# A change to a kernel

A Trainium2 kernel in raw Bass. Each change is traced through the code before it is run; then its result is given, and at the end why.

## The inputs

From the reference program:

~~~python
D_MODEL = 1024
BATCH = 1
SEQ = 256
DEPTH = 2
N_EVEN = (DEPTH + 1) // 2
N_ODD = DEPTH // 2
DIFF_HEADS = 4
DIFF_QK_DIM = 64
DIFF_V_DIM = 2 * DIFF_QK_DIM
ATTN_Q_BLOCK = 128
MOBA_HEADS = 4
MOBA_HEAD_DIM = 128
MOBA_BLOCK = 256
MOBA_TOPK = 3
MOBA_Q_CHUNK = 64
DIFF_QK_W = DIFF_HEADS * 2 * DIFF_QK_DIM
DIFF_V_W = DIFF_HEADS * DIFF_V_DIM
MOBA_W = MOBA_HEADS * MOBA_HEAD_DIM
HY_IN_W = 2 * DIFF_QK_W + DIFF_V_W + 3 * MOBA_W
HY_MIX_W = DIFF_V_W + MOBA_W
GLA_HEADS = 4
GLA_K_W = D_MODEL // 2
GLA_V_W = D_MODEL
GLA_DK = GLA_K_W // GLA_HEADS
GLA_DV = GLA_V_W // GLA_HEADS
GLA_GATE_RANK = 16
GLA_GATE_NORM = 16.0
GLA_CHUNK = 64
GLA_IN_W = 2 * GLA_K_W + 2 * GLA_V_W + GLA_GATE_RANK
D_FF = 4 * D_MODEL
ROPE_THETA = 10000.0
LN_EPS = 1e-5
RMS_EPS = 1e-5
DEEPNORM_ALPHA = (2 * DEPTH) ** 0.25
DEEPNORM_BETA = (8 * DEPTH) ** -0.25
N_MIXERS = 2
N_ATTN_LAYERS = (DEPTH + 1) // 2
N_POOL_LAYERS = DEPTH // 2
GRID_W = 64
EPS = 1e-6
HEAD_DIM = 64
N_KV_HEADS = 4
def setup_inputs(seed=0):
    out = dict(first_inputs(seed))
    for name, value in second_inputs(seed + 1).items():
        if name != "x":
            out[name + "_2"] = value
    return out
def setup_inputs(seed=0):
    import zlib
    import numpy as np
    out = dict(_drawn_inputs(seed))
    spreads = {}
    factors = {'diff_subln': 8.0,
     'gla_b_gate': 8.0,
     'gla_norm': 8.0,
     'attn_norm_2': 3.687,
     'attn_q_gain_2': 8.0,
     'attn_k_gain_2': 7.687,
     'xattn_norm_2': 7.551,
     'mem_norm_2': 5.282,
     'ffn_conv_b_2': 2.941}
    for name, (base, spread) in spreads.items():
        noise = np.random.default_rng([zlib.crc32(name.encode()), seed]).standard_normal(out[name].shape)
        drawn = base * np.exp(spread * noise) if base else spread * noise
        out[name] = jnp.asarray(drawn.astype(out[name].dtype))
    for name, factor in factors.items():
        out[name] = (out[name] * factor).astype(out[name].dtype)
    return out
~~~

## The kernel

This version passes the check below. Parts that the changes do not touch are left out, as marked.

~~~python
from contextlib import ExitStack
import numpy as np
import concourse.bass as bass
from concourse import mybir
from concourse.alu_op_type import AluOpType as ALU
ACT = mybir.ActivationFunctionType
AX = mybir.AxisListType.X
F32 = mybir.dt.float32
F32R = mybir.dt.float32r
BF16 = mybir.dt.bfloat16
U8 = mybir.dt.uint8
P = 128
D = 1024
T = 256
TT = T // P
KT = D // P
# ... lines 17 to 30 left out
CH = 512
# ... lines 32 to 42 left out
C_ROPE_M = C_ROPE_D + 4 * 64
C_ROPE_X = C_ROPE_M + 4 * 128
C_ALL = C_ROPE_X + 4 * 64
A_NAT = 0
HY_P, HY_PT, HY_SQ = 6144, 7168, 8192
SQ_R, SQ_H, SQ_JUNK = 0, 1024, 2048
# ... lines 49 to 55 stand in the diff
PO_M, PO_W = 0, 2048
A_ALL = 9728
class Stage:
    slabs = frees = readies = 0
    def __init__(self, n, evacs, readies=0, prep=4):
        self.s0, self.f0, self.r0 = Stage.slabs, Stage.frees, Stage.readies
# ... lines 62 to 67 left out
def plan():
    Stage.slabs = Stage.frees = Stage.readies = 0
    st = {}
# ... lines 71 to 87 left out
    for i in range(2):
        if i:
            st["kv1"] = Stage(6, 2 + 2, 2, 0)
        st[f"xq{i}"] = Stage(4, 4)
        st[f"xo{i}"] = Stage(4, 0, 2)
# ... lines 93 to 95 left out
    for name, stage in st.items():
        if name in PREPS:
            stage.prep = PREPS.index(name)
# ... lines 99 to 101 left out
PREPS = ["hy_in", "hy_out", "ffn0", "gla", "gla_out", "ffn1", "qkv", "wo", "xq0", "xo0", "conv0", "xq1", "xo1", "conv1"]
# ... lines 103 to 108 left out
def xn_count(name, t=TT - 1):
    return 2 * XNS.index(name) + t + 1
def x_count(name, t=TT - 1):
    return 2 * XS.index(name) + t + 1
def norm_count(name, t=TT - 1):
    return 2 * NORMS.index(name) + t + 1
def at(i, step, k):
    return k if i is None else i * step + k
def build(nc, d):
    st, S = plan()
    out = d["out"]
    with ExitStack() as ctx:
        def sb(name, shape, dt=F32):
            return ctx.enter_context(nc.sbuf_tensor(name, shape, dt))
        def sem(name):
            return ctx.enter_context(nc.semaphore(name))
        wh = sb("wh", [P, RING, SLAB], F32R)
        wl = sb("wl", [P, LOWS, SLAB], F32R)
        raw = nc.alloc_sbuf_tensor_at("raw", [P, LOWS, SLAB], F32, offset=nc.sbuf_base - 4 * LOWS * SLAB)
        xhl = sb("xhl", [P, KT, 2, T], F32R)
# ... lines 129 to 137 stand in the diff
        zero_bf = sb("zero_bf", [P, CH], BF16)
        bfc = sb("bfc", [P, 2 * P], BF16)
        lam = sb("lam", [P, 4])
        subln = sb("subln", [P, 1])
        qkg = sb("qkg", [P, 2, 64])
        ropeg = sb("ropeg", [P, 4, TT, 64])
# ... lines 144 to 158 left out
        pall = ctx.enter_context(nc.psum_tensor("ps", [P, 8, CH], F32))
        ps = [pall[:, i, :] for i in range(8)]
        xh, xl = xhl[:, :, 0, :], xhl[:, :, 1, :]
# ... lines 162 to 164 left out
        def table(col, w):
            return con[:, col:col + TT * w].rearrange("p (t w) -> p t w", t=TT)
# ... lines 167 to 169 left out
        def ar(col, *dims):
            n = int(np.prod(dims))
            v = arena[:, col:col + n]
            if len(dims) == 2:
                v = v.rearrange("p (a b) -> p a b", b=dims[1])
            elif len(dims) == 3:
                v = v.rearrange("p (a b c) -> p a b c", b=dims[1], c=dims[2])
            return v
        xflat = xn[:, :, :].rearrange("p t d -> p (t d)")
        mem = [qk[:, 8:16, :].rearrange("p a b -> p (a b)").rearrange("p (t d) -> p t d", t=TT), ar(XA_K, TT, D)]
        kv_out = ar(KV_OUT, 2, T)
        at_gain = ar(AT_G, 1, D)[:, 0, :]
        qk_hi = qk[:, 8:16, :].rearrange("p a b -> p (a b)")
        wup = qk_hi[:, 0:512]
        hlow = qk_hi[:, 1024:1280]
        kd = xn[:, 0, :].rearrange("p (t n) -> p t n", t=TT)
        maskbf, identbf = bfc[:, 0:P], bfc[:, P:2 * P]
# ... lines 187 to 192 stand in the diff
        def bank2(b):
            return ps[b].rearrange("p (a t) -> p a t", t=T)
        def bank4(b):
            return ps[b].rearrange("p (a t) -> p a t", t=P)
        def halves(b):
            return [pall[:, b:b + 2, k * T:(k + 1) * T] for k in range(2)]
# ... lines 199 to 209 left out
        slab_used = sem("slab_used")
        bank_free = sem("bank_free")
        bank_ready = sem("bank_ready")
        tr_done = sem("tr_done")
        xh_done = sem("xh_done")
# ... lines 215 to 250 left out
        pT_ready = sem("pT_ready")
        pT_copied = sem("pT_copied")
        wT_copied = sem("wT_copied")
        pv_done = sem("pv_done")
        q_sums = sem("q_sums")
        p_norm = sem("p_norm")
        q_copied = sem("q_copied")
# ... lines 258 to 263 stand in the diff
        hid_sq = sem("hid_sq")
        hid_hi = sem("hid_hi")
        hid_lo = sem("hid_lo")
        conv_mid = sem("conv_mid")
        conv_tap = sem("conv_tap")
# ... lines 269 to 293 left out
        fill_done = sem("fill_done")
        kv_stored = sem("kv_stored")
        kv_loaded = sem("kv_loaded")
        last_values = sem("last_values")
# ... lines 298 to 310 left out
        QK_PAIRS = [("gqa", t, j) for t in range(TT) for j in range(4)]
        XA_PAIRS = [("x", t, j) for j in range(2) for t in range(TT)]
        Q_HY, Q_QK = 0, len(HY_PAIRS)
        Q_XA = [Q_QK + len(QK_PAIRS), Q_QK + len(QK_PAIRS) + len(XA_PAIRS)]
        SCALE = {"diff": 64 ** -0.5, "moba": 128 ** -0.5, "gqa": 64 ** -0.5, "x": 256 ** -0.5}
# ... lines 316 to 345 left out
        def _(sp):
            def load(s):
                if s >= LOWS:
                    sp.wait_ge(slab_used, s - LOWS + 1)
# ... lines 350 to 367 left out
        def _(pool):
# ... lines 369 to 375 left out
            def step(ins):
                order[0] += 1
                ins.then_inc(pool_order, 1)
                pool.wait_ge(pool_order, order[0])
# ... lines 380 to 469 left out
            nc.gpsimd.dma_start(xk[:, :, :].rearrange("p (j a) t -> p j (a t)", a=2), kv.rearrange("j p n -> p j n")).then_inc(kv_loaded, 16)
# ... lines 471 to 499 left out
        def _(act):
            order = [0]
            def step(ins):
                order[0] += 1
                ins.then_inc(act_order, 1)
                act.wait_ge(act_order, order[0])
# ... lines 506 to 528 left out
            def copy_low(stage, j, dst, bank, scale=1.0):
                act.wait_ge(slab_used, stage.s0 + j + 1)
                nc.scalar.activation(dst, halves(bank)[1], ACT.Copy, scale=scale).then_inc(q_low, 1)
# ... lines 532 to 630 left out
            def conv(name, l, base, cbase):
# ... lines 632 to 635 left out
                def mid(part, dst, ft, e, i):
                    act.wait_ge(bank_free, at(i, 8, stage.f0 + 4 + e + 1))
                    for a in range(2):
                        f = at(i, 8, ft + a)
                        ins = nc.scalar.activation(dst[:, a, :], u[:, part, a, :], ACT.Identity,
                                                   scale=cw[:, l, 1, bass.ds(f, 1)], bias=cw[:, l, 3, bass.ds(f, 1)])
                    ins.then_inc(conv_mid, 1)
                def group(g, i=None):
# ... lines 644 to 655 left out
                    nc.scalar.activation(u[:, 1], halves(2)[1], ACT.Copy).then_inc(up_low, 1)
                    mid(1, cv[:, g % 2], FT2 + 2 * g, 2 * g + 1, i)
                    split(up + 1 + LOOKAHEAD, i, 12)
                    if g == CV_GROUPS - 1:
                        act.wait_ge(tail_sq, l + 1)
                        nc.scalar.activation(hh[:, g % 2, 0, :], h[:, g % 2, 0:T], ACT.Copy).then_inc(tail_hi, 1)
                        act.wait_ge(hid_sq, base + g + 1)
                        nc.scalar.activation(hh[:, g % 2, 1, :], h[:, g % 2, T:2 * T], ACT.Copy).then_inc(hid_hi, 1)
                    else:
                        act.wait_ge(hid_sq, at(i, 4, base + g + 1))
                        nc.scalar.activation(hh[:, g % 2, :, :].rearrange("p k t -> p (k t)"), h[:, g % 2, :], ACT.Copy).then_inc(hid_hi, 1)
# ... lines 667 to 678 left out
            def half_split(s, h):
                part = slice(h * SLAB // 2, (h + 1) * SLAB // 2)
                act.wait_ge(raw_loaded[s] if h else half_loaded[s], 16)
                nc.scalar.activation(wh[:, s, part], raw[:, s, part], ACT.Copy).then_inc(wh_ready if h else half_hi, 1)
# ... lines 683 to 691 left out
            def copy_nat(c):
                copy_a(g, (c, 2 * c), lambda t: nat[:, t, c * CH:(c + 1) * CH], base=4 if c == 5 else 0,
                       scale={0: SCALE["diff"], 2: SCALE["moba"]}.get(c, 1.0))
# ... lines 695 to 702 left out
            nc.scalar.activation(cw[:, :, :, :].rearrange("p l a j -> p (l a j)"), ps[7][:, 0:16 * FT2], ACT.Copy).then_inc(cw_done, 1)
# ... lines 704 to 708 left out
            def diff_squares(t):
                act.wait_ge(pv_done, Q_HY + 6 * t + 4)
                nc.scalar.activation(ar(HY_SQ, TT, CH)[:, t, :], ps[out_bank("diff", t, 0)][:, :], ACT.Square).then_inc(sq_done, 1)
# ... lines 712 to 729 left out
            act.wait_ge(slab_used, g.s0 + 1)
            nc.scalar.activation(hlow[64:P, :], bank2(2)[64:P, 1, :], ACT.Copy).then_inc(bank_free, 1)
# ... lines 732 to 743 left out
            for t in range(TT):
                act.wait_ge(b_ready, t + 1)
                nc.scalar.activation(ar(GL_B, 4, T)[:, :, t * P:(t + 1) * P], bank4(6 + t), ACT.Copy).then_inc(b_copied, 1)
# ... lines 747 to 763 left out
            for t in range(TT):
                rv = ar(A_NAT, TT, 2048)[:, t, D:2 * D]
                act.wait_ge(bank_free, g.f0 + 4 + 5 + 8)
                nc.scalar.activation(rv, rv, ACT.Silu).then_inc(r_act, 1)
                if t == 0:
                    act.wait_ge(lv_ready, 17)
                    nc.scalar.activation(ar(GL_A01, 4, P), bank4(4), ACT.Copy).then_inc(a01_done, 1)
# ... lines 771 to 791 left out
            def mem_values(c):
                g = st["kv1"]
                for t in range(TT):
                    if t:
                        act.wait_ge(slab_used, g.s0 + 4 + 2 * c)
                    else:
                        act.wait_ge(bank_ready, g.r0 + c + 1)
                    nc.scalar.activation(ar(XA_V, TT, D)[:, t, c * CH:(c + 1) * CH], ps[4 + 2 * c + t][:, :], ACT.Copy)\
                        .then_inc(last_values if c else bank_free, 1)
# ... lines 801 to 811 left out
            for c, (h0, nh) in enumerate(QK_HEADS):
                splits(g, 2 * c, 2 * c + 2)
                copy_a(g, (c, 2 * c), lambda t: nat[:, t, QKV_COLS[c]:QKV_COLS[c] + CH], base=4)
                for t in range(TT):
                    e = 2 * c + t
                    act.wait_ge(bank_free, g.f0 + 4 + e + 1)
# ... lines 818 to 824 left out
            def exps_q(k):
# ... lines 826 to 828 left out
                if k >= 2:
                    act.wait_ge(pT_ready, q - 1)
                sc = score_bank("gqa", k % 2, T)
                for u in range(4):
                    h = 4 * j + u
                    ins = nc.scalar.activation(ar(QK_P, 2, 4, T)[:, k % 2, u, :], sc[:, u // 2, u % 2, :], ACT.Exp, bias=nb[:, t, h:h + 1],
                                               scale=qsc[:, t, 0, h:h + 1], accum_out=rs[:, t, h:h + 1])
# ... lines 836 to 854 left out
            for l in range(2):
                if l == 0:
                    splits(st["wo"], 3, 4)
                    splits(st["fillG"], 0, 1)
                    prep("xq0")
# ... lines 860 to 866 stand in the diff
                    act.wait_ge(nb_ready, q + 1)
                    if k >= 2:
                        act.wait_ge(pT_ready, q - 1)
                    for u in range(2):
                        h = 2 * j + u
# ... lines 872 to 890 stand in the diff
                    splits(st["fillH"], 0, 1)
                else:
                    rms_stats(X, x_ready, x_at("xo1"), (0,))
                    splits(st["xo1"], 1, 3)
                    prep("conv1", base=4, ts=(0,))
# ... lines 896 to 902 left out
                if l == 0:
                    g = st["kv1"]
# ... lines 905 to 908 left out
                    for b in range(4):
                        act.wait_ge(pmix_ready, b + 1)
                        nc.scalar.activation(mix[:, 2 * b:2 * b + 2, :], bank2(4 + b), ACT.Copy).then_inc(pmix_done, 1)
                    splits(g, 2, 3)
                    rms_stats(X, x_ready, x_at("pool"))
                    nc.scalar.activation(lam[:, 0:1], lam[:, 1:2], ACT.Exp, scale=0.0)
# ... lines 915 to 922 left out
            nc.scalar.activation(xn[:, 1, 0:CH], X[:, 1, 0:CH], ACT.Square, scale=D ** -0.5, accum_out=var[:, 1, 0:1])
            act.wait_ge(x_ready, x_count("conv1"))
            nc.scalar.activation(xn[:, 1, CH:D], X[:, 1, CH:D], ACT.Square, scale=D ** -0.5, accum_out=var[:, 1, 1:2]).then_inc(var_ready, 1)
        @block.vector
        def _(dve):
            order = [0]
            def step(ins):
                order[0] += 1
                ins.then_inc(dve_order, 1)
            def sync():
                dve.wait_ge(dve_order, order[0])
# ... lines 934 to 942 left out
            def prep(name, base=0, ts=range(TT)):
                for t in ts:
                    for half in range(2):
                        dve.wait_ge(xh_done, 4 * PREPS.index(name) + 2 * t + half + 1)
                        part = slice(4 * half, 4 * half + 4), slice(t * P, (t + 1) * P)
                        dst, src, hi = xl[:, part[0], part[1]], bank4(tr_bank(t, half, base, name)), xh[:, part[0], part[1]].bitcast(F32)
                        if name == "hy_out" and half == 0:
                            nc.vector.scalar_tensor_tensor(dst, src, subln[:, 0:1], hi, ALU.mult, ALU.subtract).then_inc(bank_free, 1)
                        else:
                            nc.vector.tensor_tensor(dst, src, hi, ALU.subtract).then_inc(bank_free, 1)
            def add_low(k, dst, bank, scale=1.0):
                dve.wait_ge(q_low, k + 1)
                nc.vector.scalar_tensor_tensor(dst, halves(bank)[0], scale, dst, ALU.mult, ALU.add).then_inc(bank_free, 1)
# ... lines 956 to 969 left out
            def mem_prep(l):
                for t in range(TT):
                    for half in range(2):
                        dve.wait_ge(mem_hi, 4 * l + 2 * t + half + 1)
                        part = slice(4 * half, 4 * half + 4), slice(t * P, (t + 1) * P)
                        nc.vector.tensor_tensor(mT[:, part[0], 1, part[1]], bank4(4 + t + 2 * half), mT[:, part[0], 0, part[1]].bitcast(F32),
                                                ALU.subtract).then_inc(mem_lo, 1)
# ... lines 977 to 989 left out
            def ln_scale(kind, l, t):
# ... lines 991 to 993 left out
                nc.vector.scalar_tensor_tensor(X[:, t, :], X[:, t, :], rstd[:, t, 0:1], bb, ALU.mult, ALU.add).then_inc(x_ready, 1)
# ... lines 995 to 1003 left out
            def ln_ffn(l, f):
                w = wait_ffn(st[f"ffn{l}"].s0 + 2 * SQ_GROUPS, f)
                gg, bb = gain(f"ln_ffn_g{l}"), gain(f"ln_ffn_b{l}")
                for t in range(TT):
# ... lines 1008 to 1019 left out
                    nc.vector.scalar_tensor_tensor(X[:, t, :], xn[:, t, :], rstd[:, t, 0:1], bb, ALU.mult, ALU.add).then_inc(x_ready, 1)
            def wait_a(stage):
                def w(c, t):
                    if t == 0:
                        dve.wait_ge(bank_ready, stage.r0 + c + 1)
                    else:
                        dve.wait_ge(slab_used, stage.s0 + 2 * c + 2)
                return w
            def wait_x(stage):
                def w(c, t):
                    if t == 0:
                        dve.wait_ge(bank_ready, stage.r0 + c + 1)
                    else:
                        dve.wait_ge(slab_used, stage.s0 + 3 + c)
                return w
            def wait_ffn(s_end, f):
                def w(c, t):
                    if t == 0:
                        dve.wait_ge(ff_first, f + 1)
                    else:
                        dve.wait_ge(slab_used, s_end)
# ... lines 1041 to 1077 left out
            def softmax(pairs, q0, after, first=None):
                def post(q):
                    kind, t, j = pairs[q - q0]
                    w = width(kind, t)
                    if kind == "diff":
# ... lines 1083 to 1090 left out
                        nc.vector.scalar_tensor_tensor(p[:, 0, 0:w], p[:, 1, 0:w], rr[:, t, c:c + 1], p[:, 0, 0:w],
                                                       ALU.mult, ALU.add).then_inc(diff_w, 1)
                    else:
                        dve.wait_ge(pT_ready, q + 1)
# ... lines 1095 to 1334 left out
            for t in range(TT):
                dve.wait_ge(ln_done, t + 1)
                nc.vector.scalar_tensor_tensor(gg[:, t, :], ps[4 + t][:, :], 0.0, gTmp[:, t, :], ALU.min, ALU.subtract).then_inc(g_ready, 1)
# ... lines 1338 to 1340 left out
            dve.wait_ge(bank_free, g.f0 + 9)
# ... lines 1342 to 1369 left out
            def gla_sums(t):
                dve.wait_ge(sq_done, TT + t + 1)
                nc.vector.tensor_reduce(var[:, t, 0:4], xn[:, t, :].rearrange("p (h w) -> p h w", w=T), AX, ALU.add).then_inc(var_ready, 1)
# ... lines 1373 to 1402 left out
            def head_sums(c, t):
                h0, nh = QK_HEADS[c]
                dve.wait_ge(sq_done, 2 * TT + 2 * c + t + 1)
                nc.vector.tensor_reduce(var[:, t, h0:h0 + nh], ar(QK_SQ, 2, CH)[:, t, 0:64 * nh].rearrange("p (h w) -> p h w", w=64),
                                        AX, ALU.add).then_inc(var_ready, 1)
# ... lines 1408 to 1444 left out
            for c in (1, 2):
# ... lines 1446 to 1449 left out
                for t in range(TT):
                    dve.wait_ge(bank_free, g.f0 + 4 + 2 * c + t + 1)
                    dve.wait_ge(rope_done, 4 + 2 * (c - 1) + t + 1)
                    x, tmp = axial(c, t)
                    nc.vector.tensor_tensor(x, x, tmp, ALU.add).then_inc(rope_done, 1)
# ... lines 1455 to 1472 left out
            def copy_q(k):
                dve.wait_ge(pT_ready, Q_QK + k + 1)
                if k >= 2:
                    dve.wait_ge(tr_done, 4 * PREPS.index("wo") + k // 2)
# ... lines 1477 to 1499 left out
            mem_prep(1)
            residual_rms(st["wo"], "xattn0", "xattn_norm0")
            for l in range(2):
                if l == 0:
                    prep("xq0")
# ... lines 1505 to 1511 stand in the diff
                    nc.vector.tensor_reduce(nb[:, t, 2 * j:2 * j + 2], bank2(k % 2), AX, ALU.max, negate=True).then_inc(nb_ready, 1)
                def turn_x(k):
# ... lines 1514 to 1547 stand in the diff
                if l == 0:
                    residual_rms(st["xo0"], "ffn0", "ffn_norm0")
                    prep("conv0")
                    splits(st["xo0"], 3, 4)
                else:
                    w = wait_x(st["xo1"])
# ... lines 1554 to 1571 left out
                if l:
                    dve.wait_ge(last_down, 1)
                    nc.vector.tensor_tensor(X[:, 1, 0:CH], ps[5][:, :], X[:, 1, 0:CH], ALU.add).then_inc(last_half, 1)
# ... lines 1575 to 1577 left out
                if l == 0:
                    g = st["kv1"]
# ... lines 1580 to 1582 left out
                    for t in range(TT):
                        for c in range(2):
                            cs = slice(c * CH, (c + 1) * CH)
# ... lines 1586 to 1602 left out
        def _(pe):
            def slab(s, i=None, step=0):
                pe.wait_ge(wl_ready, at(i, step, s + 1))
            def prep(src, w, v, base=0, warm=0, ts=range(TT), pairs=None):
                for t in ts:
# ... lines 1608 to 1610 left out
                    for half in range(2):
# ... lines 1612 to 1614 left out
                        ins.then_inc(tr_done, 1)
# ... lines 1616 to 1618 left out
            def chunk_a(stage, c, j, free=None, base=0, between=None, x=(xh, xl)):
                for half in range(2):
# ... lines 1621 to 1626 left out
                    for t, ks in ((0, (0, 1)), (1, (0, 1)), (0, (2, 3)), (1, (2, 3))) if s < 2 else [(t, range(4)) for t in range(TT)]:
                        if s < 2 and (t, ks[0]) == (0, 2):
                            slab(s)
                        if half == 0:
                            pe.wait_ge(bank_free, (stage.f0 if free is None else free) + 2 * c + t + 1)
                        if free is None and c == 0:
                            pe.wait_ge(bank_free, stage.f0 + (4 if half else 2 * t + 1))
# ... lines 1634 to 1642 left out
                    ins.then_inc(slab_used, 1)
                    if between:
                        between(half)
            def project_heads(stage, in_first, in_last=None):
                for t in range(TT):
                    ts = slice(t * P, (t + 1) * P)
                    for half in range(2):
                        for c in range(2):
# ... lines 1651 to 1656 left out
                            for k in range(4):
                                kt = 4 * half + k
                                if t == 0 and c == 0 and k % 2 == 0:
                                    pe.wait_ge(bank_free, stage.f0 + kt // 2 + 1)
# ... lines 1661 to 1663 left out
                            if t:
                                ins.then_inc(slab_used, 1)
# ... lines 1666 to 1669 left out
            def project_out(stage, src, w, v, between=None, first=True):
                if first:
                    prep(src, w, v, ts=(0,))
                for t in range(TT):
                    ts = slice(t * P, (t + 1) * P)
                    for c in range(2):
                        for half in range(2):
# ... lines 1677 to 1682 left out
                            if c == 0:
                                pe.wait_ge(bank_free, stage.f0 + 2 * t + half + 1)
# ... lines 1685 to 1691 left out
                            if t == 1:
                                ins.then_inc(slab_used, 1)
# ... lines 1694 to 1703 left out
            def keys(s, bank, mid=None, late=None):
# ... lines 1705 to 1716 left out
                ins.then_inc(slab_used, 1)
            def fill(gap, k=0, mid=None, late=None):
# ... lines 1719 to 1737 left out
                ins.then_inc(slab_used, 1)
            def slab_up(s, bank, tiles=(0, 1), i=None, step=0, stage=None):
                slab(s, i, step)
                wa, wb = pair(s, T)
                if stage:
                    pe.wait_ge(bank_free, stage.f0 + 2)
                for a in tiles:
                    o = bank2(bank)[:, a, :]
                    cs = slice(a * P, (a + 1) * P)
                    for kt in range(KT):
                        if stage and a == tiles[0] and kt % 4 == 0:
                            pe.wait_ge(xh_done, 4 * stage.prep + 3 + kt // 4)
                        nc.tensor.matmul(o, wa[:, kt, cs], xh[:, kt, :], start=(kt == 0), stop=False)
                        nc.tensor.matmul(o, wb[:, kt, cs], xh[:, kt, :], start=False, stop=False)
                    for kt in range(KT):
                        if stage and a == tiles[0] and kt % 4 == 0:
                            pe.wait_ge(bank_free, stage.f0 + 3 + kt // 4)
                        ins = nc.tensor.matmul(o, wa[:, kt, cs], xl[:, kt, :], start=False, stop=(kt == KT - 1))
                ins.then_inc(slab_used, 1)
            def slab_wide(s, bank, i=None, step=0, stage=None):
                slab(s, i, step)
                wa, wb = pair(s, T)
                if stage:
                    pe.wait_ge(bank_free, stage.f0 + 2)
                for a in range(2):
                    if stage and a:
                        pe.wait_ge(bank_free, stage.f0 + 3)
                    for kt in range(KT):
                        if stage and a == 0 and kt % 4 == 0:
                            pe.wait_ge(xh_done, 4 * stage.prep + 3 + kt // 4)
                        nc.tensor.matmul(ps[bank + a][:, 0:T], wb[:, kt, a * P:(a + 1) * P], xh[:, kt, :], start=(kt == 0), stop=False,
                                         skip_group_check=True)
                for a in range(2):
                    for kt in range(KT):
                        if stage and a == 0 and kt % 4 == 0:
                            pe.wait_ge(bank_free, stage.f0 + 3 + kt // 4)
                        ins = nc.tensor.matmul(ps[bank + a], wa[:, kt, a * P:(a + 1) * P], xhl[:, kt, :, :], start=False, stop=(kt == KT - 1),
                                               skip_group_check=True)
                ins.then_inc(slab_used, 1)
# ... lines 1777 to 1788 left out
            def slab_down(s, par, i=None, step=0):
# ... lines 1790 to 1793 left out
                ins.then_inc(slab_used, 1)
            def ffn(name, base, fills):
                stage = st[name]
                s0 = stage.s0
                def up(g, i=None):
                    if g:
                        pe.wait_ge(bank_free, at(i, TURN // 2, stage.f0 + g + 3))
# ... lines 1801 to 1806 left out
                pe.wait_ge(fill_done, fills)
# ... lines 1808 to 1827 left out
                down_part(s, g % 2, 1, 1).then_inc(slab_used, 1)
                for c in range(2):
                    ins = down_part(s + 1, (g + 1) % 2, 1, c, last=True)
                ins.then_inc(slab_used, 1)
            def conv(name, base):
                stage = st[name]
                s0 = stage.s0
                def up(g, i=None):
                    s = s0 + 3 * g - 1 if g else s0
                    for a in range(2):
                        pe.wait_ge(bank_free, at(i, 8, stage.f0 + 2 * g + a + 3 if g else stage.f0 + 2 + 2 * a))
# ... lines 1839 to 1842 left out
                def last_down_slab():
# ... lines 1844 to 1855 left out
                    down_part(s, par, 1, 1, True).then_inc(slab_used, 1)
# ... lines 1857 to 1873 left out
                def up_by_token():
                    open_up(0, 2)
                    pe.wait_ge(wh_ready, s0 + 2)
                    pe.wait_ge(bank_free, stage.f0 + 2)
# ... lines 1878 to 1888 left out
                    pe.wait_ge(xh_done, 4 * stage.prep + 4)
                    for e in range(2):
                        tile_low(e, 1)
                        pe.wait_ge(bank_free, stage.f0 + 4)
                        for a in range(2):
                            ins = tile_high(e, a, 1)
                        ins.then_inc(slab_used, 1)
                if name == "conv0":
                    open_down(4, 5, 6)
                    up(0)
                    pe.wait_ge(fill_done, 10)
# ... lines 1900 to 1915 left out
            def blocks(base, fills, src, w, v, warm=0, warm_at=0, bank=4, fs=None):
                ea = (base + 1) // 2
                fs = fs or range(len(fills))
                for f in fs:
# ... lines 1920 to 1924 left out
                    for a in range(2):
                        for t in range(TT):
                            ins = nc.tensor.transpose(bank2(bank + f % 4)[:, a, t * P:(t + 1) * P], src(2 * f + a, t), ident)
                    ins.then_inc(blk_T, 1)
            def scores(q, bank, kind, t, j):
                w = width(kind, t)
                ts = slice(t * P, (t + 1) * P)
                both = score_bank(kind, bank, w)
                if kind in ("diff", "moba"):
                    nc.tensor.matmul(bank2(bank)[:, :, ts], identbf, maskbf.unsqueeze(1).to_broadcast([P, 2, P]), start=True, stop=False, skip_group_check=True)
                if kind == "diff":
                    ins = nc.tensor.matmul(both, qk[:, j, ts], key_pairs(kind, j)[:, :, 0:w], start=False, stop=True, skip_group_check=True)
                elif kind == "gqa":
                    for a in range(2):
                        for u in range(2):
                            hs = slice(64 * u, 64 * u + 64)
                            ins = nc.tensor.matmul(both[:, a, u, :], qk[hs, 2 * j + a, ts], qk[hs, 8 + j, :], start=True, stop=True)
                else:
                    for u in range(2):
                        o = bank2(bank)[:, u, 0:w]
                        if kind == "moba":
# ... lines 1946 to 1955 stand in the diff
            def probs_T(q, kind, t, j):
                w = width(kind, t)
                p = ar(pbuf(kind)[0], 2, 2, T)[:, q % 2]
                if kind == "diff":
                    ndiff[0] += 1
# ... lines 1961 to 1963 left out
                for u in range(1 if kind == "diff" else 2):
                    for k in range(w // P):
                        c = u * w + k * P
                        o = ps[ring(kind) + q % 2][:, c:c + P]
                        ins = nc.tensor.transpose(o, p[:, u, k * P:(k + 1) * P], ident)
                ins.then_inc(pT_ready, 1)
            def values(q, kind, t, j, v):
                w = width(kind, t)
                pT = ar(pbuf(kind)[1], 2, CH)[:, q % 2]
# ... lines 1973 to 1975 left out
                if kind == "moba":
                    pe.wait_ge(bank_free, st["hy_in"].f0 + 4 + 12)
                if kind == "moba" and t:
                    pe.wait_ge(moba_free, 1)
                bank = ps[out_bank(kind, t, j)]
                for u in range(1 if kind == "diff" else 2):
# ... lines 1982 to 1986 left out
                    for k in range(n):
                        c = u * w + k * P
                        ins = nc.tensor.matmul(o, pT[:, c:c + P], v[:, k, vc:vc + vw], start=(k == 0), stop=(k == n - 1))
                ins.then_inc(pv_done, 1)
            def probs_q(k):
# ... lines 1992 to 1999 left out
                ins.then_inc(pT_ready, 1)
            def values_q(k, v):
                _, t, j = QK_PAIRS[k]
                pe.wait_ge(q_copied, k + 2)
                if t:
                    pe.wait_ge(bank_free, st["wo"].f0 + 1 + j // 2)
                for b in range(TT):
                    for a in range(2):
                        pT = gqa_pT(k + a).rearrange("p (u b s) -> p u b s", b=TT, s=P)[:, :, b, :]
# ... lines 2009 to 2011 left out
                ins.then_inc(tr_done, 1)
# ... lines 2013 to 2051 left out
            def first_scores(half):
                if half == 0:
                    hy_blocks(range(4, 8))
                    pe.wait_ge(bank_free, st["hy_in"].f0 + 4 + 10)
                    for k in range(2):
                        scores(Q_HY + k, k, *HY_PAIRS[k])
            pe.wait_ge(bank_free, st["hy_in"].f0 + 4 + 8)
# ... lines 2059 to 2074 left out
            pe.wait_ge(bank_free, g.f0 + 5)
            pe.wait_ge(fill_done, 2)
            for t in range(TT):
                nc.tensor.matmul(ps[4 + t][:, :], hlow[:, t * P:(t + 1) * P], wup, start=True, stop=True).then_inc(z_ready, 1)
            slab_wide(g.s0 + 2, 2)
            pe.wait_ge(bank_free, g.f0 + 6)
# ... lines 2081 to 2086 left out
            pe.wait_ge(bank_free, g.f0 + 7)
            slab_wide(g.s0 + 4, 2)
            def level(lv):
# ... lines 2090 to 2092 left out
                if lv == 0:
                    pe.wait_ge(bank_free, g.f0 + 9)
# ... lines 2095 to 2110 left out
            pe.wait_ge(bank_free, g.f0 + 8)
# ... lines 2112 to 2118 left out
            pe.wait_ge(bank_free, g.f0 + 4 + 5 + 8)
# ... lines 2120 to 2142 left out
            for c in range(3):
                if c == 2:
                    qk_blocks(range(2))
                pe.wait_ge(fill_done, 5 + min(c, 1))
                chunk_a(st["qkv"], c, 2 * c, base=4)
            pe.wait_ge(bank_free, st["qkv"].f0 + 4 + 4)
# ... lines 2149 to 2171 left out
            pe.wait_ge(fill_done, 8)
# ... lines 2173 to 2181 left out
            def last_pairs(at):
# ... lines 2183 to 2191 left out
                if at == (1, 0, 1):
                    pe.wait_ge(bank_free, st["wo"].f0 + 4)
                    mem_prep(1)
            project_out(st["wo"], None, None, None, last_pairs, first=False)
            for l in range(2):
# ... lines 2197 to 2200 left out
                def scores_x(k):
                    scores(Q_XA[l] + k, k % 2, *XA_PAIRS[k])
                def probs_x(k):
                    pe.wait_ge(x_norm, len(XA_PAIRS) * l + k + 1)
                    p = ar(XA_P, 2, 2, T)[:, k % 2]
                    for u in range(2):
                        for b in range(TT):
                            c = u * T + b * P
# ... lines 2209 to 2216 stand in the diff
                    for h in range(2 * j, 2 * j + 2):
# ... lines 2218 to 2230 stand in the diff
                scores_x(0)
                scores_x(1)
                slab_wide(g.s0 + 3, 6)
                probs_x(0)
                probs_x(1)
                scores_x(2)
# ... lines 2237 to 2247 left out
                if l == 0:
                    for j in range(2):
                        keys(st["kv1"].s0 + j, j)
# ... lines 2251 to 2254 left out
                    for ct in range(KT):
                        for t in range(TT):
                            lo, hi = (0, P + POOL_REACH) if t == 0 else (P - POOL_REACH, T)
                            ins = nc.tensor.matmul(bank2(4 + ct // 2)[:, ct % 2, lo:hi], xn[:, t, ct * P:(ct + 1) * P],
# ... lines 2259 to 2262 left out
                    pe.wait_ge(bank_free, st["kv1"].f0 + 2)
# ... lines 2264 to 2279 left out
def constants():
# ... lines 2281 to 2286 left out
    def axial():
        row = np.repeat(np.arange(T // 64, dtype=f), 64)
        col = np.tile(np.arange(64, dtype=f), T // 64)
# ... lines 2290 to 2407 left out
~~~

## The check

Each version is built for the chip and then run in the instruction-level simulator with its race detector on. The run must end, and the outputs must be finite and agree with the reference within bounds. A version can fail by a data race, a semaphore race, a deadlock, NaN or inf, wrong values, a read of memory that it has not written, or a refusal by the build. The simulator fills memory that was never written with NaN and refuses most reads of bytes that still belong to an earlier tile. The race detector takes semaphore waits and drains, with what follows from them, as order. Queue order serves between TensorE's matmuls and transposes, except in the row-tile case below; on another engine it does not order a compute instruction's write after an earlier compute instruction's read, whatever the distance. It also counts as data races, when nothing orders them, two engines on one PSUM bank and 32-partition quadrant, reads included; two matmuls from different row tiles of one tiling mode into one bank and quadrant; and two Pool instructions in which different Q7 cores both read or both write the same 16 partitions, the cores being counted from each operand's start partition. A wait on an engine's compute instruction covers its earlier compute instructions. Most reads of SBUF or PSUM bytes last written under another tensor's name are refused, padding included.

## Change 1, to the kernel above

~~~diff
--- before.py
+++ after.py
@@ -49,7 +49,7 @@
 CV_G, CV_V, CV_S, CV_H, CV_U = 0, 1024, 2048, 3072, 4096
 GL_G, GL_B, GL_Z, GL_ATT, GL_A01 = 4096, 5120, 6144, 8192, 9216
 QK_SQ, QK_TMP, QK_P, QK_PT = 3072, 4096, 3072, 4096
-XA_P, XA_PT, XA_K, XA_V = 0, 1024, 5632, 7680
+XA_P, XA_PT, XA_KH, XA_PL, XA_K, XA_V = 0, 1024, 2048, 4096, 5632, 7680
 FF_HH, FF_HL = 7680, 8704
 AT_G = 4096
 KV_OUT = 5120
@@ -129,9 +129,17 @@
         mT = sb("mT", [P, KT, 2, T], F32R)
         X = sb("X", [P, TT, D])
         xn = sb("xn", [P, TT, D])
+        v_hi = nc.alloc_sbuf_tensor_at("v_hi", [P, TT, D], F32R, offset=nc.sbuf_base - 4 * TT * D)
         arena = sb("arena", [P, A_ALL])
         hh, hl = [nc.alloc_sbuf_tensor_at(name, [P, 2, 2, T], F32R, offset=nc.sbuf_base - 4 * (A_ALL - col)) for name, col in (("hh", FF_HH), ("hl", FF_HL))]
+        def rounded(name, shape, col):
+            return nc.alloc_sbuf_tensor_at(name, shape, F32R, offset=nc.sbuf_base - 4 * (A_ALL - col))
+        k_hi, k_lo = rounded("k_hi", [P, KT, T], XA_KH), rounded("k_lo", [P, 2 + KT, T], KV_OUT)
+        p_hi, p_lo = rounded("p_hi", [P, 2, CH], XA_PT), rounded("p_lo", [P, 2, CH], XA_PL)
+        v_lo = rounded("v_lo", [P, TT, D], XA_V)
         qk = sb("qk", [P, 16, T])
+        q_hi = nc.alloc_sbuf_tensor_at("q_hi", [P, KT, T], F32R, offset=nc.sbuf_base - 4 * 16 * T)
+        q_lo = nc.alloc_sbuf_tensor_at("q_lo", [P, KT, T], F32R, offset=nc.sbuf_base - 4 * 8 * T)
         gains = sb("gains", [P, 2, D])
         con = sb("con", [P, C_ALL])
         lvmask = sb("lvmask", [P, 8 * P], U8)
@@ -187,6 +195,10 @@
         lam_in = ar(HY_PT, 4, 64)
         xk = ar(XA_K, KT, T)
         mix = qk[:, 0:8, :]
+        def k_piece(l, j):
+            return kv_out if (l, j) == (1, 0) else xk[:, 2 * j:2 * j + 2, :]
+        def k_low(l, j):
+            return k_lo[:, 0:2, :] if (l, j) == (1, 0) else k_lo[:, 2 * j + 2:2 * j + 4, :]
         cw_rows = qk[0:2 * FT2, 0:4, :].rearrange("p a b -> p (a b)").rearrange("p (l a f) -> p l a f", l=2, f=P)
         gE = xflat.rearrange("p (e h t) -> p e h t", e=2, t=T)
         gTmp = xflat[:, 1024:2048].rearrange("p (t n) -> p t n", t=TT)
@@ -258,6 +270,11 @@
         x_sums = sem("x_sums")
         x_norm = sem("x_norm")
         x_copied = sem("x_copied")
+        k_high = sem("k_high")
+        k_split = sem("k_split")
+        v_high = sem("v_high")
+        v_split = sem("v_split")
+        p_high = sem("p_high")
         sq_done = sem("sq_done")
         up_low = sem("up_low")
         q_low = sem("q_low")
@@ -860,7 +877,27 @@
                     fill_out("G")
                 g = st[f"xq{l}"]
                 def queries(j):
-                    copy_low(g, j, qk[:, 2 * j:2 * j + 2, :], 2 * j, SCALE["x"])
+                    act.wait_ge(slab_used, g.s0 + j + 1)
+                    nc.scalar.activation(q_hi[:, 2 * j:2 * j + 2, :], halves(2 * j)[0], ACT.Copy, scale=SCALE["x"]).then_inc(q_low, 1)
+                def key_hi(j):
+                    if l == 0:
+                        act.wait_ge(kv_loaded, 16)
+                    elif j < 2:
+                        act.wait_ge(fill_done, 9 + j)
+                    else:
+                        act.wait_ge(bank_free, st["kv1"].f0 + j - 1)
+                    nc.scalar.activation(k_hi[:, 2 * j:2 * j + 2, :], k_piece(l, j), ACT.Copy).then_inc(k_high, 1)
+                def value_hi(t):
+                    if l == 0:
+                        act.wait_ge(fill_done, 8)
+                    else:
+                        act.wait_ge(last_values, t + 1)
+                    nc.scalar.activation(v_hi[:, t, :], ar(XA_V, TT, D)[:, t, :], ACT.Copy).then_inc(v_high, 1)
+                def probs_hi(k):
+                    act.wait_ge(pT_ready, Q_XA[l] + k + 1)
+                    if k >= 2:
+                        act.wait_ge(tr_done, 4 * PREPS.index(f"xo{l}") + 2)
+                    nc.scalar.activation(p_hi[:, k % 2, :], ps[2 + k % 2][:, :], ACT.Copy).then_inc(p_high, 1)
                 def exps_x(k):
                     _, t, j = XA_PAIRS[k]
                     q = Q_XA[l] + k
@@ -872,19 +909,33 @@
                         ins = nc.scalar.activation(ar(XA_P, 2, 2, T)[:, q % 2, u, :], bank2(k % 2)[:, u, :], ACT.Exp,
                                                    bias=nb[:, t, h:h + 1], accum_out=rs[:, t, h:h + 1])
                     ins.then_inc(exp_done, 1)
+                def heads_hi(h):
+                    act.wait_ge(tr_done, 4 * PREPS.index(f"xo{l}") + h + 1)
+                    nc.scalar.activation(xh[:, 2 * h:2 * h + 2, :], bank2(4 + h), ACT.Copy).then_inc(xh_done, 1)
                 for j in range(3):
                     splits(g, j, j + 1)
+                    if j < 2:
+                        key_hi(2 * j)
+                        key_hi(2 * j + 1)
+                    else:
+                        value_hi(0)
                     queries(j)
                 splits(g, 3, 4)
                 exps_x(0)
                 exps_x(1)
+                value_hi(1)
                 queries(3)
+                probs_hi(0)
+                probs_hi(1)
                 splits(st[f"xo{l}"], 0, 1)
                 exps_x(2)
                 exps_x(3)
-                for h in range(4):
-                    act.wait_ge(tr_done, 4 * PREPS.index(f"xo{l}") + h + 1)
-                    nc.scalar.activation(xh[:, 2 * h:2 * h + 2, :], bank2(4 + h), ACT.Copy).then_inc(xh_done, 1)
+                heads_hi(0)
+                probs_hi(2)
+                heads_hi(1)
+                probs_hi(3)
+                heads_hi(2)
+                heads_hi(3)
                 if l == 0:
                     splits_stats(st["xo0"], "xo0")
                     splits(st["xo0"], 3, 4)
@@ -1505,7 +1556,18 @@
                     splits(st["wo"], 3, 4)
                     splits(st["fillG"], 0, 1)
                 def queries(j):
-                    add_low(4 + 4 * l + j, qk[:, 2 * j:2 * j + 2, :], 2 * j, SCALE["x"])
+                    high, rest = q_hi[:, 2 * j:2 * j + 2, :].bitcast(F32), qk[:, 8 + 2 * j:10 + 2 * j, :]
+                    dve.wait_ge(q_low, 4 + 4 * l + j + 1)
+                    step(nc.vector.scalar_tensor_tensor(rest, halves(2 * j)[0], SCALE["x"], high, ALU.mult, ALU.subtract))
+                    sync()
+                    nc.vector.scalar_tensor_tensor(q_lo[:, 2 * j:2 * j + 2, :], halves(2 * j)[1], SCALE["x"], rest, ALU.mult, ALU.add)\
+                        .then_inc(bank_free, 1)
+                def key_lo(j):
+                    dve.wait_ge(k_high, 4 * l + j + 1)
+                    nc.vector.tensor_tensor(k_low(l, j), k_piece(l, j), k_hi[:, 2 * j:2 * j + 2, :].bitcast(F32), ALU.subtract).then_inc(k_split, 1)
+                def value_lo(t):
+                    dve.wait_ge(v_high, 2 * l + t + 1)
+                    nc.vector.tensor_tensor(v_lo[:, t, :], ar(XA_V, TT, D)[:, t, :], v_hi[:, t, :].bitcast(F32), ALU.subtract).then_inc(v_split, 1)
                 def most_x(k):
                     _, t, j = XA_PAIRS[k]
                     dve.wait_ge(scores_ready, Q_XA[l] + k + 1)
@@ -1514,34 +1576,38 @@
                     _, t, j = XA_PAIRS[k]
                     dve.wait_ge(exp_done, Q_XA[l] + k + 1)
                     nc.vector.reciprocal(rr[:, t, 2 * j:2 * j + 2], rs[:, t, 2 * j:2 * j + 2]).then_inc(x_sums, 1)
-                def copy_x(k):
-                    dve.wait_ge(pT_ready, Q_XA[l] + k + 1)
-                    if k >= 2:
-                        dve.wait_ge(tr_done, 4 * PREPS.index(f"xo{l}") + 2)
-                    nc.vector.tensor_copy(ar(XA_PT, 2, CH)[:, k % 2, :], ps[2 + k % 2][:, :]).then_inc(x_copied, 1)
+                def probs_lo(k):
+                    dve.wait_ge(p_high, 4 * l + k + 1)
+                    nc.vector.tensor_tensor(p_lo[:, k % 2, :], ps[2 + k % 2][:, :], p_hi[:, k % 2, :].bitcast(F32), ALU.subtract).then_inc(x_copied, 1)
                 def low_x(h):
                     dve.wait_ge(xh_done, 4 * PREPS.index(f"xo{l}") + h + 1)
                     rows = slice(2 * h, 2 * h + 2)
                     nc.vector.tensor_tensor(xl[:, rows, :], bank2(4 + h), xh[:, rows, :].bitcast(F32), ALU.subtract).then_inc(bank_free, 1)
                 for j in range(3):
                     splits(st[f"xq{l}"], j, j + 1)
+                    if j < 2:
+                        key_lo(2 * j)
+                        key_lo(2 * j + 1)
+                    else:
+                        value_lo(0)
                     queries(j)
                 most_x(0)
                 most_x(1)
                 turn_x(0)
                 splits(st[f"xq{l}"], 3, 4)
                 turn_x(1)
+                value_lo(1)
                 queries(3)
-                copy_x(0)
-                copy_x(1)
+                probs_lo(0)
+                probs_lo(1)
                 most_x(2)
                 most_x(3)
                 turn_x(2)
                 turn_x(3)
                 low_x(0)
-                copy_x(2)
+                probs_lo(2)
                 low_x(1)
-                copy_x(3)
+                probs_lo(3)
                 splits(st[f"xo{l}"], 0, 1)
                 low_x(2)
                 low_x(3)
@@ -1946,10 +2012,14 @@
                             ins = nc.tensor.matmul(o, qk[:, 8 + 2 * j + u, ts], qk[:, 12 + 2 * j + u, 0:w], start=False, stop=True, skip_group_check=True)
                         else:
                             pe.wait_ge(bank_free, st[f"xq{int(q >= Q_XA[1])}"].f0 + 4 + 2 * j + u + 1)
+                            l = int(q >= Q_XA[1])
+                            pe.wait_ge(k_split, 4 * l + 2 * j + u + 1)
                             for k in range(2):
                                 b = 2 * (2 * j + u) + k
-                                kb = kv_out[:, b, :] if q >= Q_XA[1] and b < 2 else xk[:, b, :]
-                                ins = nc.tensor.matmul(o, qk[:, b, ts], kb, start=(k == 0), stop=(k == 1))
+                                kl = k_low(l, 2 * j + u)[:, k, :]
+                                nc.tensor.matmul(o, q_hi[:, b, ts], k_hi[:, b, :], start=(k == 0), stop=False)
+                                nc.tensor.matmul(o, q_hi[:, b, ts], kl, start=False, stop=False)
+                                ins = nc.tensor.matmul(o, q_lo[:, b, ts], k_hi[:, b, :], start=False, stop=(k == 1))
                 ins.then_inc(scores_ready, 1)
             ndiff = [0]
             copied = [0, 0]
@@ -2209,8 +2279,7 @@
                             ins = nc.tensor.transpose(ps[2 + k % 2][:, c:c + P], p[:, u, b * P:(b + 1) * P], ident)
                     ins.then_inc(pT_ready, 1)
                 def values_x(j):
-                    v = ar(XA_V, TT, D)
-                    pT = ar(XA_PT, 2, CH)
+                    pe.wait_ge(v_split, TT * l + TT)
                     pe.wait_ge(x_copied, len(XA_PAIRS) * l + 2 * j + 2)
                     if j == 0:
                         pe.wait_ge(bank_free, g.f0 + 4 + 3)
@@ -2218,13 +2287,14 @@
                         for e in range(2):
                             o = bank2(4 + h)[:, e, :].rearrange("p (t s) -> p t s", s=P)
                             for b in range(TT):
-                                c = (h % 2) * T + b * P
-                                ins = nc.tensor.matmul(o, v[:, b, h * T + e * P:h * T + (e + 1) * P], pT[:, :, c:c + P], start=(b == 0), stop=(b == TT - 1))
+                                c, vs = (h % 2) * T + b * P, slice(h * T + e * P, h * T + (e + 1) * P)
+                                nc.tensor.matmul(o, v_hi[:, b, vs], p_hi[:, :, c:c + P], start=(b == 0), stop=False)
+                                nc.tensor.matmul(o, v_hi[:, b, vs], p_lo[:, :, c:c + P], start=False, stop=False)
+                                ins = nc.tensor.matmul(o, v_lo[:, b, vs], p_hi[:, :, c:c + P], start=False, stop=(b == TT - 1))
                         ins.then_inc(tr_done, 1)
                 for j in range(3):
                     slab_wide(g.s0 + j, 2 * j, stage=None if j else g)
                 if l == 0:
-                    pe.wait_ge(kv_loaded, 16)
                     pe.wait_ge(fill_done, 9)
                 else:
                     pe.wait_ge(last_values, TT)
~~~

### Trace

1. Hunks in order.
   - Constants: XA_KH=2048 and XA_PL=4096 are added.
   - Tensors: aliases v_hi (over xn), k_hi, k_lo, p_hi, p_lo, v_lo (arena), q_hi and q_lo (qk). Helpers k_piece and k_low. Semaphores k_high, k_split, v_high, v_split, p_high.
   - ACT: queries(j) writes q_hi; key_hi, value_hi, probs_hi and heads_hi are placed in its stream.
   - DVE: queries(j) builds q_lo; key_lo and value_lo are added; probs_lo replaces copy_x.
   - PE: three products per score term and per value term, with waits on k_split and v_split; the kv_loaded wait is dropped.

2. Arena map in fp32 columns: XA_P 0..1024, p_hi 1024..2048, k_hi 2048..4096 (8*256), p_lo 4096..5120, k_lo 5120..7680 (10*256), v_lo 7680..9728. The end equals A_ALL=9728. k_lo rows 0:2 are exactly kv_out (5120..5632), and rows 2:10 are exactly xk (5632..7680). No two live new pieces overlap, except the intended in-place pairs. The new bytes are aliases, so SBUF does not grow.

3. Are the alias offsets right? hh and hl are both allocated from an unchanged `nc.sbuf_base` after arena, so the call does not move the base. v_hi follows xn directly with size 4*TT*D, which matches xn. q_hi starts 16*T words back (rows 0:8) and q_lo 8*T back (rows 8:16). They fit.

4. Names. k_piece is read as arena; for l=0 the DMA writes xk as arena. key_lo(j) reads piece j and writes k_low(0,j)=k_lo[2j+2:2j+4], the same bytes and element positions. Later reads are only as k_lo. For (1,0), kv_out maps to k_lo[0:2]. `rest` is written and read as qk, then replaced as q_lo. value_lo(0) turns only t=0 into v_lo; value_hi(1) reads arena t=1. No cross-name read is printed.

5. Query arithmetic. slab_wide leaves W*xh in halves[0] and Wh*xl in halves[1]. q_hi = round(s*h0), rest = s*h0 - q_hi, q_lo = s*h1 + rest. The sum is the old query. rest is read by the next DVE instruction, and `step(...)` then `sync()` orders it, as the Trainium skill's Vector page requires for a same-engine read after write. q_low is incremented once per j as before, and the waited value 4+4l+j+1 matches old add_low. bank_free still rises once per j, and it follows q_low, so PE's wait covers both halves.

6. Keys. Trips j=0,1 issue key_hi 0..3, so k_high reaches 4 per l, and key_lo waits 4l+j+1. PE for pair k=0 (j=0) waits k_split 4l+1 and 4l+2; for k=2 it waits 4l+3 and 4l+4. All four arrive before queries(1) on DVE. For l=0, ACT waits kv_loaded 16, so DVE and PE are ordered behind the DMA through k_high and k_split; dropping PE's wait is covered. For l=1, key_hi(2) waits kv1.f0+1 and key_hi(3) waits kv1.f0+2, matching the two `keys(st["kv1"].s0 + j, j)` evacuations. Pieces 0 and 1 wait fill_done 9 and 10; the writers are in left-out lines, but conv0's `fill_done, 10` wait shows both totals are reached before l=1.

7. Could the earlier kv_loaded wait deadlock? ACT now needs the DMA before queries(0), where PE needed it after slab_wide 2. The Pool lines before that DMA are left out. A Pool wait on work that stands behind `key_hi(0)` would close a cycle, and none is printed.

8. Values. v_hi overlays xn, which is the rms scratch and normalised prep source. Before the loop, ACT runs prep("xq0"), which depends on PE transposes of xn, so v_hi's write should come after those reads. For l=1, pooling reads xn before pmix_ready, and the xq1 prep again precedes. xn is next written after xo results, which PE computes after the value matmuls. X, the residual, is separate. value_hi waits fill_done 8 (l=0) or last_values t+1 (l=1). last_values rises only at c=1, and the c=0 copies come earlier on ACT. Must mem_values(1) precede the l=1 loop? The old ACT loop had no such call between queries and exps_x(0), while PE's scores waited `last_values, TT`; it therefore stands before. No cycle. v_split is 2l+2, as PE waits.

9. Probabilities. probs_hi(k) reads bank 2+k%2 after pT_ready; probs_lo reads it after p_high; x_copied follows both, so ACT and DVE never share the bank at once, and a PE reuse behind x_copied covers both readers. At k=2, the wait `tr_done ... + 2` means heads 0 and 1 have finished with slot 0 of p_hi and p_lo. p_lo gets that order through p_high. values_x(1) waits x_copied 4l+4.

10. Stream order. PE runs scores 0 and 1, slab 3, probs 0 and 1, scores 2; the rest is left out. ACT runs exps 0 and 1, value_hi(1), queries(3), probs_hi 0 and 1, exps 2 and 3, heads_hi(0), probs_hi(2), heads_hi(1), probs_hi(3). slab 3 and scores 2 need only items before probs_hi(0) or DVE's queries(3), which itself waits for value_hi(1), queued earlier on ACT. values_x(0) needs probs_lo(0) and probs_lo(1), which precede exps 2. DVE's low_x(0), probs_lo(2), low_x(1), probs_lo(3) mirrors ACT. probs_x(2) needs turn_x(2), queued before low_x(0). No cycle is found.

11. PE operands. Both sides of each product are F32R and written as F32R by ACT or DVE, as xhl is. Score start is at k=0's first product and stop at k=1's third; the value group starts at b=0 and stops at b=1's third. `p_hi[:, :, c:c+P]` is 2x128, matching o. The two u groups of one bank run one after the other, so the second start clears the bits of a finished group, which the Trainium skill's PSUM page allows. DVE inputs start in the same quadrant, and probs_lo has one PSUM input.

12. Do the old tenants of 2048..5120 or qk rows 8:16 survive wrongly? QK_P is consumed by PE before xq0; prep("xq0") follows. mem[0] is last transposed by mem_prep(0), during hy_in, into mT. Conv0's pieces end before pooling. at_gain (4096..5120) would clash with p_lo only if a gain were live across the x stage; its load and use are left out, and that range also serves QK_P and CV_U around this stage.

13. Weighing: no printed line shows a fault. The riskiest new access is v_hi over xn, closed by ACT's preceding prep and by PE's order before xo. The remaining doubts are at_gain's lifetime and the Pool order before the kv DMA. The forecast is a pass.

Verdict before the run: it passes the check (chance of passing: 80 in 100).

### Result

The version passed the check. It also gave the right result on a Trainium2 chip.

## Why change 1 passed

A near version failed with a data race:

~~~text
RaceCondition: Single-core race (core 0)
READ(arena) without proper synchronization with prior op WRITE(arena) which is Activation instruction #582, but this READ is only synchronized with Activation instructions through #580.
Prior Instruction I-2228 : ACT Activation wait:S[bank_ready]>=23 out=[dt.float32@arena_set+8192:[[9728, 128], [1, 512]]] in=[dt.float32@ps_set+3072:[[4096, 128], [1, 512]], 0, 1, 0] func=ActivationFunctionType.Copy  update:S[last_values]++1
Current Instruction I-2248 : ACT Activation out=[dt.float32r@v_hi_50_set:[[2048, 128], [1, 1024]]] in=[dt.float32@arena_set+7680:[[9728, 128], [1, 1024]], 0, 1, 0] func=ActivationFunctionType.Copy  update:S[v_high]++1
~~~

From that version to this one:

~~~diff
--- before.py
+++ after.py
@@ -883,6 +883,14 @@
                     if l == 0:
                         act.wait_ge(kv_loaded, 16)
+                    elif j < 2:
+                        act.wait_ge(fill_done, 9 + j)
+                    else:
+                        act.wait_ge(bank_free, st["kv1"].f0 + j - 1)
                     nc.scalar.activation(k_hi[:, 2 * j:2 * j + 2, :], k_piece(l, j), ACT.Copy).then_inc(k_high, 1)
                 def value_hi(t):
+                    if l == 0:
+                        act.wait_ge(fill_done, 8)
+                    else:
+                        act.wait_ge(last_values, t + 1)
                     nc.scalar.activation(v_hi[:, t, :], ar(XA_V, TT, D)[:, t, :], ACT.Copy).then_inc(v_high, 1)
                 def probs_hi(k):
~~~

The tightest place is `value_hi(t)`. It reads all 1024 columns of row t of XA_V, which for l=1 the same ACT queue wrote in `mem_values`: c=0 with an increment of `bank_free`, c=1 with one of `last_values`. Queue order does not make a ScalarE write visible to a later ScalarE read. The check counts waits and drains as order, and the Trainium skill's Vector page reports stale same-engine reads, a ScalarE accumulator case among them.

`act.wait_ge(last_values, t + 1)` supplies the order. Value 1 is the c=1 copy of t=0, value 2 that of t=1, and each covers the earlier c=0 copies.

The near version lacked these waits. Its message names the pair: the write at `arena_set+8192` (7680 + 512, so t=0, c=1) with `S[last_values]++1`, Activation #582, against the `v_hi` read from 7680 over 1024 columns, synchronized only through #580. The kernel before the change read these values on PE behind `pe.wait_ge(last_values, TT)`. That wait stays on PE and does nothing for the new ACT read that the message names. The added `key_hi` waits are meant to order the key reads, whose writers are in left-out lines. The message names only the value read. The new version also gave the right result on the chip.

The trace in hindsight. The forecast was right. Step 8 decided it: it ties `value_hi` to `last_values t+1`, notes that this rises only at c=1, and places the c=0 copies earlier on ACT. It did not say that ACT queue order alone would not serve, so that the wait is indispensable; step 13 ranked `v_hi` over `xn` as riskiest instead. Step 7 (Pool work before the DMA into `xk`), step 8 (the xn scratch and the `fill_done` writers) and step 12 (the lifetime of `at_gain`) rested partly on left-out lines. The pass settles those doubts for the simulator, and the chip result shows right values there.

To carry over. When a change moves the first read of a buffer from PE to ACT, and ACT itself wrote that buffer, check for a wait or an explicit drain on ACT before the new read that covers the last write that the read covers; neither ACT queue order nor the old PE wait alone orders it.
